# A change to a kernel

A Trainium2 kernel in Tile. Each change is traced through the code before it is run; then its result is given, and at the end why.

## The inputs

From the reference program:

~~~python
D_MODEL = 1024
BATCH = 1
SEQ = 512
DEPTH = 2
N_A = DEPTH // 2
N_B = DEPTH - N_A
MEM_LEN = 256
MEM_HEADS = 4
MEM_DH = D_MODEL // (2 * MEM_HEADS)
MEM_WIDTH = MEM_HEADS * MEM_DH
GLA_HEADS = 4
GLA_DV = D_MODEL // (2 * GLA_HEADS)
GLA_DK = GLA_DV // 2
GLA_QK = GLA_HEADS * GLA_DK
GLA_V = GLA_HEADS * GLA_DV
GLA_RANK = 16
GLA_TAU = 16.0
GLA_CHUNK = 64
NSA_HEADS = 8
NSA_GROUPS = 2
NSA_HPG = NSA_HEADS // NSA_GROUPS
NSA_DH = D_MODEL // (2 * NSA_HEADS)
NSA_WIDTH = NSA_HEADS * NSA_DH
KV_WIDTH = NSA_GROUPS * NSA_DH
CMP_BLOCK = 32
CMP_STRIDE = 16
CMP_HIDDEN = 256
SEL_BLOCK = 64
SEL_TOPN = 16
WINDOW = 512
Q_BLOCK = 128
FFN_DIM = ((8 * D_MODEL // 3 + 127) // 128) * 128
CONV_WIDTH = 3
EPS = 1e-6
A_PROJ = 2 * GLA_QK + 2 * GLA_V + GLA_RANK + MEM_WIDTH
B_PROJ = NSA_WIDTH + 3 * NSA_HEADS + MEM_WIDTH
SHARED_KV_PROJ = 6 * KV_WIDTH
F32 = jnp.float32
DEPTH_2 = 1
D_MIX = D_MODEL
SC_WIDTH = D_MIX // 4
SC_GROUPS = 4
SC_KERNEL = 3
GDN_WIDTH = D_MIX // 2
def setup_inputs(seed=0):
    out = dict(first_inputs(seed))
    for name, value in second_inputs(seed + 1).items():
        if name != "x":
            out[name + "_2"] = value
    return out
def setup_inputs(seed=0):
    import zlib
    import numpy as np
    out = dict(_drawn_inputs(seed))
    spreads = {}
    factors = {'g_mem': 8.0,
     'conv_b': 6.011,
     'a_b_alpha': 8.0,
     'a_g_head': 4.194,
     'g_kv': 8.0,
     'pe_k': 8.0,
     'w_norm_mix_2': 2.681,
     'w_gdn_norm_2': 28.567,
     'w_norm_ffn_2': 12.223,
     'w_norm_final_2': 7.743,
     'g_ffn': 3.217,
     'pe_v': 8.0}
    for name, (base, spread) in spreads.items():
        noise = np.random.default_rng([zlib.crc32(name.encode()), seed]).standard_normal(out[name].shape)
        drawn = base * np.exp(spread * noise) if base else spread * noise
        out[name] = __import__('jax').numpy.asarray(drawn.astype(out[name].dtype))
    for name, factor in factors.items():
        out[name] = (out[name] * factor).astype(out[name].dtype)
    return out
~~~

## The kernel

This version passes the check below. Parts that the changes do not touch are left out, as marked.

~~~python
import math
from contextlib import contextmanager
import numpy as np
import concourse.bacc as bacc
import concourse.bass as bass
import concourse.tile as tile
from concourse import mybir
from concourse.bass_utils import run_bass_kernel_spmd
F32 = mybir.dt.float32
F32R = mybir.dt.float32r
AF = mybir.ActivationFunctionType
ALU = mybir.AluOpType
AX = mybir.AxisListType
PSUM = bass.MemoryType.PSUM
P = 128
T = 512
D = 1024
KC = 8
FF = 2816
NJ = FF // P
EPS = 1e-6
CHUNKS = ((0, 6), (6, 12), (12, 17), (17, 22))
NEG = -1.0e30
def unit_list():
    u = []
    full = tuple(range(KC))
    def f(key, src, l, cols):
        u.append((key, src, l, full, cols, P))
    def t(key, src, l, cols):
        u.append((key + (0,), src, l, (0, 1, 2, 3), cols, len(cols)))
        u.append((key + (1,), src, l, (4, 5, 6, 7), cols, len(cols)))
# ... lines 32 to 83 left out
def unit_map():
    m, off = {}, 0
    for key, src, l, kcs, cols, width in unit_list():
        m[key] = (off, len(kcs), width)
        off += P * len(kcs) * width
    return m, off
VEC = (("gmix", 16), ("gffn", 16), ("gmem", 16), ("gkv", 8), ("gfin", 8), ("wn2", 8), ("wf2", 8),
       ("wfin2", 8), ("cw", 132), ("cb", 44), ("fc2", 132), ("sconv", 6), ("gconv", 48),
       ("ghead", 1), ("gdnn", 1), ("pek", 16), ("pev", 16), ("alog", 16), ("dtb", 16))
CST = (("ident", 128), ("masks", 1024), ("tri", 128), ("strict", 128), ("nlow", 128),
       ("nones", 128), ("negm", 128))
CPH = (("mlev", 1152), ("alibi", 512), ("cdist", 128), ("qsc", 4))
SMALL = (("walpha", 256), ("wck2", 128), ("wcv2", 128))
def offsets(spec):
    m, o = {}, 0
    for n, w in spec:
        m[n] = (o, w)
        o += w
    return m, o
def constants():
# ... lines 104 to 106 left out
    masks = np.zeros((P, 8, P))
    mlev = np.zeros((P, 9, P))
    for l in range(7):
        h = 64 >> l
        blk, up = i // (2 * h), (i // h) % 2
        masks[:, l] = (blk[:, None] == blk[None, :]) & (up[:, None] == 0) & (up[None, :] == 1)
        mid = blk * 2 * h + h
        a = i[:, None]
        hi = (a >= mid[None, :]) & (a <= i[None, :]) & (up[None, :] == 1)
        lo = (a > i[None, :]) & (a < mid[None, :]) & (up[None, :] == 0)
        mlev[:, l] = (hi | lo) / 16.0
    masks[:, 7] = np.eye(P)
    mlev[:, 7] = (i[:, None] <= i[None, :]) / 16.0
    mlev[:, 8] = (i[:, None] > i[None, :]) / 16.0
    c["masks"], c["mlev"] = masks.reshape(P, -1), mlev.reshape(P, -1)
    c["tri"] = i[:, None] <= i[None, :]
    c["strict"] = i[:, None] < i[None, :]
# ... lines 124 to 134 left out
    c["qsc"] = 0.125 * 2.0 ** (np.arange(4)[None, :] + 4 * (i[:, None] >= 64) + 1.0)
    cat = lambda spec: np.concatenate([np.asarray(c[n], np.float32).reshape(P, w) for n, w in spec], axis=1)
    return cat(CST), cat(CPH)
def layout(inp):
# ... lines 139 to 142 left out
    wp = np.zeros(total, np.float32)
    for key, src, l, kcs, cols, width in unit_list():
        w = x[src] if l is None else x[src][l]
        off = m[key][0]
        v = wp[off:off + P * len(kcs) * width].reshape(P, len(kcs), width)
        v[:, :, :len(cols)] = w.reshape(-1, P, w.shape[-1])[list(kcs)][:, :, cols].transpose(1, 0, 2)
    col = lambda a: np.asarray(a, np.float32).reshape(-1, P).T
    rep = lambda a: np.broadcast_to(np.tile(np.asarray(a, np.float32).reshape(-1), 4)[None, :], (P, 16))
    pe = lambda a: a.reshape(16, P).T
    vec = {"gmix": col(x["g_mix"]), "gffn": col(x["g_ffn"]), "gmem": col(x["g_mem"]), "gkv": col(x["g_kv"]),
# ... lines 153 to 156 left out
           "pev": pe(x["pe_v"]), "alog": rep(x["gdn_a_log_2"]), "dtb": rep(x["gdn_dt_bias_2"])}
    vec = np.concatenate([vec[n].reshape(P, w) for n, w in VEC], axis=1)
    wal = np.zeros((P, 256), np.float32)
    wal[:16] = x["a_w_alpha"][0]
    wal[16] = x["a_b_alpha"][0]
    w2 = lambda a: a.reshape(2, P, 64).transpose(1, 0, 2).reshape(P, P)
    small = np.concatenate([wal, w2(x["w_ck2"]), w2(x["w_cv2"])], axis=1)
    ck = lambda a: a.reshape(4, 4, P, 256).transpose(0, 2, 1, 3).reshape(4, P, 1024)
    wc1 = np.stack([ck(x["w_ck1"]), ck(x["w_cv1"])])
# ... lines 166 to 169 left out
    return {k: np.ascontiguousarray(v, dtype=np.float32) for k, v in out.items()}
class Net:
    def __init__(self, tc, ins, out):
        self.tc, self.nc, self.ins, self.out = tc, tc.nc, ins, out
        nc = self.nc
        self.V, self.A, self.G, self.PE = nc.vector, nc.scalar, nc.gpsimd, nc.tensor
        self.umap = unit_map()[0]
        self.voff, self.nv = offsets(VEC)
        self.coff, self.ncst = offsets(CST)
        self.n = 0
        self.flip = 0
        pool = lambda name, bufs, **k: tc.tile_pool(name=name, bufs=bufs, **k)
        self.pools = (pool("keep", 1), pool("wpool", 3), pool("xr", 16), pool("tiny", 6))
        self.stag, self.ptag = "s", "aux"
    def __enter__(self):
        self.keep, self.wpool, self.xr, self.tiny = [p.__enter__() for p in self.pools]
        return self
    def __exit__(self, *a):
        for p in reversed(self.pools):
            p.__exit__(*a)
    @contextmanager
    def phase(self, name, sbuf, psum):
        self.sbufs, self.pbufs = sbuf, psum
        with self.tc.tile_pool(name=name + "_s", bufs=1, reuse_waits="tile") as self.scr, \
                self.tc.tile_pool(name=name + "_p", bufs=1, space=PSUM, reuse_waits="tile") as self.ps:
            yield
    @contextmanager
    def stream(self, stag, ptag):
        old = self.stag, self.ptag
        self.stag, self.ptag = stag, ptag
        yield
        self.stag, self.ptag = old
    def on(self, stag, ptag, gen):
        it = iter(gen)
        while True:
            with self.stream(stag, ptag):
                try:
                    next(it)
                except StopIteration as e:
                    return e.value
            yield
    def name(self, s):
        self.n += 1
        return f"{s}{self.n}"
    def s(self, shape=(P, T), tag=None, bufs=None):
        tag = tag or self.stag
        return self.scr.tile(list(shape), F32, tag=tag, name=self.name(tag), bufs=bufs or self.sbufs[tag])
    def r(self, shape=(P, T), tag=None, bufs=None):
        return self.s(shape, tag, bufs).bitcast(F32R)
    def xsplit(self, src, gain):
        h = self.xr.tile([P, T], F32R, tag="xr", name=self.name("xh"))
        l = self.xr.tile([P, T], F32R, tag="xr", name=self.name("xl"))
        return self.split(src, gain, pair=(h, l))
    def t(self, shape, tag="t", bufs=None):
        tag = self.stag + tag
        return self.tiny.tile(list(shape), F32, tag=tag, name=self.name(tag), bufs=bufs)
    def p(self, shape=(P, T), tag=None):
        tag = tag or self.ptag
        return self.ps.tile(list(shape), F32, tag=tag, name=self.name(tag), bufs=self.pbufs[tag])
    def mm(self):
        return self.p(tag="mm")
    def v(self, name, i=0, n=1):
        o = self.voff[name][0] + i
        return self.vec[:, o:o + n]
    def c(self, name):
        o, w = self.coff[name]
        return self.cst[:, o:o + w]
    def phase_const(self, name):
        o, w = offsets(CPH)[0][name]
        t = self.s((P, w), "c_" + name, 1)
        self.nc.sync.dma_start(out=t, in_=self.ins["cph"][:, o:o + w])
        return t
    def setup(self):
        nc, sync = self.nc, self.nc.sync
        self.x = [self.keep.tile([P, T], F32, name=f"x{k}") for k in range(KC)]
        self.vec = self.keep.tile([P, self.nv], F32, name="vec")
        self.small = self.keep.tile([P, 512], F32, name="small")
        self.cst = self.keep.tile([P, self.ncst], F32, name="cst")
        sync.dma_start(out=self.vec, in_=self.ins["vec"])
        for k in range(KC):
            (sync if k % 2 else nc.scalar).dma_start(out=self.x[k], in_=self.ins["xT"][k])
        self.A.dma_start(out=self.cst, in_=self.ins["cst"])
        self.A.dma_start(out=self.small, in_=self.ins["small"])
        self.ident = self.c("ident")
        self.masks = self.c("masks").rearrange("p (l t) -> p l t", l=8)
        self.ones = self.keep.tile([P, 1], F32, name="ones")
        self.G.memset(self.ones, 1.0)
    def weights(self, *key):
        off, nk, width = self.umap[key]
        n = nk * width
        raw = self.wpool.tile([P, 1024], F32, tag="raw", name=self.name("raw"), bufs=4)
        hi = self.wpool.tile([P, 1024], F32R, tag="whi", name=self.name("whi"), bufs=3)
        lo = self.wpool.tile([P, 1024], F32R, tag="wlo", name=self.name("wlo"), bufs=3)
        self.nc.sync.dma_start(out=raw[:, :n], in_=self.ins["wp"][off:off + P * n].rearrange("(p n) -> p n", p=P))
        self.A.activation(out=hi[:, :n], in_=raw[:, :n], func=AF.Copy)
        self.V.tensor_tensor(out=lo[:, :n], in0=raw[:, :n], in1=hi[:, :n].bitcast(F32), op=ALU.subtract)
        view = lambda t: t[:, :n].rearrange("p (k w) -> p k w", k=nk)
        return view(hi), view(lo)
    def acc3(self, out, wh, wl, xh, xl, first, last):
        mm = self.PE.matmul
        mm(out=out, lhsT=wh, rhs=xh, start=first, stop=False)
        mm(out=out, lhsT=wh, rhs=xl, start=False, stop=False)
        mm(out=out, lhsT=wl, rhs=xh, start=False, stop=last)
    def proj(self, key, xs, n=T):
        wh, wl = self.weights(*key)
        ps = self.mm()
        nk = wh.shape[1]
        for k in range(nk):
            self.acc3(ps[:, :n], wh[:, k], wl[:, k], xs[k][0], xs[k][1], k == 0, k == nk - 1)
        return ps
    def proj_tok(self, key, xs, nt):
        ps = [self.p((P, 2, 256), tag="mm") for _ in range(nt // 2)]
# ... lines 282 to 295 left out
    def split(self, src, gain=None, n=T, lo_eng=None, pair=None):
        h, l = pair or (self.r()[:, :n], self.r()[:, :n])
        if gain is None:
            self.A.activation(out=h, in_=src, func=AF.Copy)
            (lo_eng or self.V).tensor_tensor(out=l, in0=src, in1=h.bitcast(F32), op=ALU.subtract)
        else:
            self.A.activation(out=h, in_=src, func=AF.Copy, scale=gain)
            self.V.scalar_tensor_tensor(out=l, in0=src, scalar=gain, in1=h.bitcast(F32), op0=ALU.mult,
                                        op1=ALU.subtract)
        return h, l
    def table(self):
        self.tc.keep_in_program_order(self.nc.scalar.preload_act_table_set("natural_log_exp_and_others"))
    def sigmoid(self, out, src):
        self.A.activation(out=out, in_=src, func=AF.Abs)
        self.A.activation(out=out, in_=out, func=AF.Exp, scale=-1.0)
        self.A.activation(out=out, in_=out, func=AF.Ln, bias=1.0)
        self.V.scalar_tensor_tensor(out=out, in0=src, scalar=0.0, in1=out, op0=ALU.min, op1=ALU.subtract)
        self.A.activation(out=out, in_=out, func=AF.Exp)
    def silu(self, x, eng=None):
        g = self.s(x.shape)
        self.sigmoid(g, x)
        (eng or self.V).tensor_tensor(out=x, in0=x, in1=g, op=ALU.mult)
    def rsqrt(self, src, shape, scale, eps):
        v, y, w = self.t(shape, "rs_v"), self.t(shape, "rs_y"), self.t(shape, "rs_w")
        self.V.tensor_scalar(out=v, in0=src, scalar1=scale, scalar2=eps, op0=ALU.mult, op1=ALU.add)
        self.A.activation(out=w, in_=v, func=AF.Ln)
        self.A.activation(out=y, in_=w, func=AF.Exp, scale=-0.5)
        self.V.tensor_tensor(out=w, in0=y, in1=y, op=ALU.mult)
        self.V.tensor_tensor(out=w, in0=w, in1=v, op=ALU.mult)
        self.V.tensor_scalar(out=w, in0=w, scalar1=-0.5, scalar2=1.5, op0=ALU.mult, op1=ALU.add)
        o = self.t(shape, "rs_o", bufs=8)
        self.V.tensor_tensor(out=o, in0=y, in1=w, op=ALU.mult)
        return o
    def bcast(self, cols, ps=None):
        ps = self.p() if ps is None else ps
        for t, c in enumerate(cols):
            self.PE.transpose(ps[:, t * P:(t + 1) * P], c.to_broadcast([P, P]), self.ident)
        return ps
    def square_sum(self, tiles, scales=None, n=T, adds=None):
        acc = None
# ... lines 336 to 347 left out
    def col_sum(self, acc, n=T):
        ps = self.p()
        for t in range(n // P):
            self.PE.matmul(out=ps[:, t:t + 1], lhsT=acc[:, t * P:(t + 1) * P], rhs=self.ones, start=True, stop=True)
        return ps[:, :n // P]
    def rstd(self, acc, n=T):
        return self.rsqrt(self.col_sum(acc, n), [P, n // P], 1.0 / D, EPS)
    def spread(self, rs, n=T):
        ps = self.bcast([rs[:, t:t + 1] for t in range(n // P)])
        R = self.s()[:, :n]
        self.V.tensor_copy(R, ps[:, :n])
        return R
    def row_rstd(self, sqs, scale, eps):
        n = len(sqs)
        ps = self.p()
        for i, q in enumerate(sqs):
            for t in range(4):
                self.PE.matmul(out=ps[:, t * n + i:t * n + i + 1], lhsT=q[:, t * P:(t + 1) * P], rhs=self.ones,
                               start=True, stop=True)
        return self.rsqrt(ps[:, :4 * n], [P, 4 * n], scale, eps)
    def stack(self, src, g, n=T):
        a, b = slice(64 * g, 64 * g + 64), slice(64 - 64 * g, 128 - 64 * g)
        o = self.r()[:, :n]
        self.A.activation(out=o[a], in_=src[a], func=AF.Copy)
        self.V.tensor_tensor(out=o[b], in0=src[a], in1=o[a].bitcast(F32), op=ALU.subtract)
        return o
    def twice(self, src, g, h, l):
        a, b = slice(64 * g, 64 * g + 64), slice(64 - 64 * g, 128 - 64 * g)
        self.A.activation(out=h[a], in_=src[a], func=AF.Copy)
        self.V.tensor_tensor(out=l[a], in0=src[a], in1=h[a].bitcast(F32), op=ALU.subtract)
        self.A.activation(out=h[b], in_=src[a], func=AF.Copy)
        self.V.tensor_copy(l[b], l[a].bitcast(F32))
    def mem_kv(self, l):
        M = 256
        xs = []
        acc = None
# ... lines 384 to 402 left out
        if l == 0:
            self.G.tensor_tensor(out=acc[:, :M], in0=acc[:, :M], in1=acc[:, M:], op=ALU.add)
            self.mem_rs = self.keep.tile([P, 2], F32, name="mem_rs")
            self.V.tensor_copy(self.mem_rs, self.rstd(acc, M))
            self.mem_R = self.keep.tile([P, M], F32, name="mem_R")
# ... lines 408 to 423 left out
    def mem_head(self, h, q, mk, mv):
        M = 256
        kT = mk[h // 2][:, h % 2]
        pt = [self.s(), self.s()]
        for half in range(2):
            ps = self.p((P, 2, M))
            mx, sm = self.t([P, 2], "mx"), self.t([P, 2], "sm")
            for i in range(2):
                t = 2 * half + i
                self.PE.matmul(out=ps[:, i], lhsT=q[:, t * P:(t + 1) * P], rhs=kT, start=True, stop=True)
            self.V.tensor_reduce(out=mx, in_=ps, axis=AX.X, op=ALU.max, negate=True)
            e = self.s((P, 2, M))
            for i in range(2):
# ... lines 437 to 446 left out
            for m in range(2):
                self.V.tensor_copy(pt[m][:, half * M:(half + 1) * M], pp[:, m])
        po = self.p()
        for m in range(2):
            self.PE.matmul(out=po, lhsT=mv[m][:, h * P:(h + 1) * P], rhs=pt[m], start=m == 0, stop=m == 1)
        return self.split(po)
    def mem_attend(self, l, name, xs, R):
        mk, mv = yield from self.mem_kv(l)
        out = []
        for h in range(4):
            ps = self.proj((name, h), xs)
            q = self.s()
            self.V.scalar_tensor_tensor(out=q, in0=ps, scalar=P ** -0.5, in1=R, op0=ALU.mult, op1=ALU.mult)
            yield
            out.append(self.mem_head(h, q, mk, mv))
            yield
        return out
    def gla(self, xs, R, rs):
        V, A, G, PE = self.V, self.A, self.G, self.PE
        ident = self.ident
        ps = self.proj(("galr",), xs)
        alr = self.s()[:32]
        G.memset(alr, 1.0)
        V.tensor_tensor(out=alr[:16], in0=ps[:16], in1=R[:16], op=ALU.mult)
        q, k = [], []
        for i in range(2):
            ps = self.proj(("gq", i), xs)
            q.append(self.s())
            V.scalar_tensor_tensor(out=q[i], in0=ps, scalar=0.125, in1=R, op0=ALU.mult, op1=ALU.mult)
            ps = self.proj(("gk", i), xs)
            k.append(self.s())
            V.tensor_tensor(out=k[i], in0=ps, in1=R, op=ALU.mult)
        la = []
        wal = self.small[:17, 0:256]
        for half in range(2):
# ... lines 482 to 490 left out
            h, lo = self.r((P, 2, 256)), self.r((P, 2, 256))
            A.activation(out=h, in_=e, func=AF.Copy)
            V.tensor_tensor(out=lo, in0=e, in1=h.bitcast(F32), op=ALU.subtract)
            la += [(h[:, i], lo[:, i]) for i in range(2)]
        ml = self.s((P, 9, P), "E").rearrange("p l t -> p (l t)")
        o, w = offsets(CPH)[0]["mlev"]
        self.nc.sync.dma_start(out=ml, in_=self.ins["cph"][:, o:o + w])
        mlev = self.scr.tile([P, 1152], F32R, tag="mlev", name="mlev", bufs=1)
        V.tensor_copy(mlev, ml)
        v = [self.s() for _ in range(4)]
        for i in range(2):
            pss = self.proj_tok(("gv", i), xs, 4)
            for t in range(4):
                A.activation(out=v[t][:, i * 256:(i + 1) * 256], in_=pss[t // 2][:, t % 2], func=AF.Copy,
                             scale=rs[:, t:t + 1])
        yield
        outs, rss = [], []
        for p in range(2):
            S = None
            po = [self.p(tag="acc") for _ in range(2)]
            for t in range(4):
                tok = slice(t * P, (t + 1) * P)
                E = self.s((P, 9, P), "E")
                el = self.t([P, 1], "el")
                for g in range(3):
                    ps = self.p((P, 3, P))
                    rhs = mlev[:, g * 384:(g + 1) * 384]
                    sl = slice(p * P, (p + 1) * P)
                    PE.matmul(out=ps, lhsT=la[t][0][:, sl], rhs=rhs, start=True, stop=False)
                    PE.matmul(out=ps, lhsT=la[t][1][:, sl], rhs=rhs, start=False, stop=True)
                    A.activation(out=E[:, 3 * g:3 * g + 3], in_=ps, func=AF.Exp)
                V.tensor_copy(el, E[:, 7, P - 1:])
                for l in range(7):
                    h = 64 >> l
                    f = lambda ap: ap.rearrange("p (b u h) -> p b u h", u=2, h=h)
                    e = f(E[:, l])
                    V.tensor_tensor(out=e[:, :, 1], in0=e[:, :, 1], in1=f(q[p][:, tok])[:, :, 1], op=ALU.mult)
                    G.tensor_tensor(out=e[:, :, 0], in0=e[:, :, 0], in1=f(k[p][:, tok])[:, :, 0], op=ALU.mult)
                V.tensor_tensor(out=E[:, 7], in0=E[:, 7], in1=q[p][:, tok], op=ALU.mult)
                V.tensor_tensor(out=E[:, 8], in0=E[:, 8], in1=k[p][:, tok], op=ALU.mult)
                for hh in range(2):
                    rows = slice(64 * hh, 64 * hh + 64)
                    hd = 2 * p + hh
                    am = self.s((P, 8, P), "am")
                    for g in range(2):
                        ps = self.p((P, 4, P))
                        for l in range(4):
                            lv = 4 * g + l
                            a, b = (E[rows, lv],) * 2 if lv < 7 else (k[p][rows, tok], q[p][rows, tok])
                            PE.matmul(out=ps[:, l], lhsT=a, rhs=b, start=True, stop=True)
                        V.tensor_tensor(out=am[:, 4 * g:4 * g + 4], in0=ps, in1=self.masks[:, 4 * g:4 * g + 4],
                                        op=ALU.mult)
                    G.tensor_tensor(out=am[:, 0:4], in0=am[:, 0:4], in1=am[:, 4:8], op=ALU.add)
                    G.tensor_tensor(out=am[:, 0:2], in0=am[:, 0:2], in1=am[:, 2:4], op=ALU.add)
                    G.tensor_tensor(out=am[:, 0], in0=am[:, 0], in1=am[:, 1], op=ALU.add)
                    o = po[hh][:, tok]
                    PE.matmul(out=o, lhsT=v[t][:, hd * P:(hd + 1) * P], rhs=am[:, 0], start=True, stop=S is None)
                    if S is not None:
                        PE.matmul(out=o, lhsT=S[rows], rhs=E[rows, 7], start=False, stop=True)
                if t == 3:
                    break
                pk = self.p((P, P))
                PE.transpose(pk, E[:, 8], ident)
                kt = self.s((P, P), "kt", 2)
                A.activation(out=kt, in_=pk, func=AF.Copy)
                pS = self.p((P, P))
                for hh in range(2):
                    rows = slice(64 * hh, 64 * hh + 64)
                    hd = 2 * p + hh
                    PE.matmul(out=pS[rows], lhsT=kt[:, rows], rhs=v[t][:, hd * P:(hd + 1) * P], start=True, stop=True)
                Sn = self.s((P, P), "S", 3)
                if S is None:
                    V.tensor_copy(Sn, pS)
                else:
                    V.scalar_tensor_tensor(out=Sn, in0=S, scalar=el, in1=pS, op0=ALU.mult, op1=ALU.add)
                S = Sn
                yield
            sqs = []
            for hh in range(2):
                o, sq = self.s(), self.s()
                A.activation(out=sq, in_=po[hh], func=AF.Square)
                V.tensor_copy(o, po[hh])
                outs.append(o)
                sqs.append(sq)
            rss.append(self.row_rstd(sqs, 1.0 / P, EPS))
            yield
        return outs, rss
    def gated_norm(self, outs, cols, gain, gates):
        cat = []
        for h in range(4):
            pb = self.bcast(cols[h])
            o = outs[h]
            self.V.scalar_tensor_tensor(out=o, in0=o, scalar=gain, in1=pb, op0=ALU.mult, op1=ALU.mult)
            self.V.tensor_tensor(out=o, in0=o, in1=gates[h], op=ALU.mult)
            cat.append(self.split(o, lo_eng=self.G))
        return cat
    def silu_gates(self, name, xs, R):
        out = []
        for i in range(4):
            ps = self.proj((name, i), xs)
            z = self.s()
            self.V.tensor_tensor(out=z, in0=ps, in1=R, op=ALU.mult)
            self.silu(z, self.G)
            out.append(z)
            yield
        return out
    def fill_a(self, xs, R):
        m = yield from self.mem_attend(0, "amq", xs, R)
        yield from self.add_proj("ao", 0, m)
        return (yield from self.silu_gates("gr", xs, R))
    def fill_b(self, xs, R):
        m = yield from self.mem_attend(1, "bmq", xs, R)
        yield from self.add_proj("bo", 0, m)
    def merge(self, *gens, rates=None):
        out, live = [None] * len(gens), list(range(len(gens)))
        while live:
            for i in list(live):
                for _ in range(rates[i] if rates else 1):
                    try:
                        next(gens[i])
                    except StopIteration as e:
                        out[i] = e.value
                        live.remove(i)
                        break
        return out
    def add_proj(self, name, part, cat, done=None):
        for u in range(4):
            wh, wl = self.weights(name, part, u)
            for i in range(2):
                o = 2 * u + i
                ps = self.mm()
                c = slice(i * P, (i + 1) * P)
                for k in range(4):
                    self.acc3(ps, wh[:, k, c], wl[:, k, c], cat[k][0], cat[k][1], k == 0, k == 3)
                self.V.tensor_tensor(out=self.x[o], in0=self.x[o], in1=ps, op=ALU.add)
                if done is not None:
                    done(o)
            yield
    def conv(self, src, taps, width, bias=None, out=None):
        V = self.V
        o = self.s() if out is None else out
        if bias is None:
            V.tensor_scalar(out=o, in0=src[:, 0:T], scalar1=taps(0), scalar2=None, op0=ALU.mult)
        else:
            V.tensor_scalar(out=o, in0=src[:, 0:T], scalar1=taps(0), scalar2=bias, op0=ALU.mult, op1=ALU.add)
        for j in range(1, width):
            V.scalar_tensor_tensor(out=o, in0=src[:, j:j + T], scalar=taps(j), in1=o, op0=ALU.mult, op1=ALU.add)
        return o
    def padded(self, ps, R, width):
        w = width - 1
        t = self.s((P, 520), "pad")
        self.G.memset(t[:, 0:w], 0.0)
        self.V.tensor_tensor(out=t[:, w:w + T], in0=ps, in1=R, op=ALU.mult)
        return t[:, :w + T]
    def ffn(self, b, xs, R, done):
        V, A, G = self.V, self.A, self.G
        def pair(j):
            pa = self.proj(("up", b, j, 0), xs)
            pad = self.padded(pa, R, 3)
            if b < 2:
                c = self.conv(pad, lambda i: self.v("cw", (3 * b + i) * NJ + j), 3, self.v("cb", b * NJ + j))
            else:
                c = self.conv(pad, lambda i: self.v("fc2", 2 * NJ * i + j), 3)
            A.activation(out=c, in_=c, func=AF.Silu)
            pb = self.proj(("up", b, j, 1), xs)
            if b < 2:
                G.tensor_tensor(out=c, in0=c, in1=R, op=ALU.mult)
                V.tensor_tensor(out=c, in0=pb, in1=c, op=ALU.mult)
            else:
                pad = self.padded(pb, R, 3)
                w = self.conv(pad, lambda i: self.v("fc2", 2 * NJ * i + NJ + j), 3)
                G.tensor_tensor(out=c, in0=c, in1=w, op=ALU.mult)
            return self.split(c, lo_eng=self.G)
        def down(ci, gs):
            for o in range(KC):
                ps = self.proj(("dn", b, ci, o), gs)
                V.tensor_tensor(out=self.x[o], in0=self.x[o], in1=ps, op=ALU.add)
                if ci == len(CHUNKS) - 1:
                    done(o)
        held = None
        for ci, (j0, j1) in enumerate(CHUNKS):
            gs = [pair(j0)]
            if held is not None:
                down(*held)
            gs += [pair(j) for j in range(j0 + 1, j1)]
            held = (ci, gs)
        down(*held)
    def feeder(self, gains, square=True, sq_scale=None):
        st = {"xs": [[] for _ in gains], "acc": None}
        def done(o):
            for i, g in enumerate(gains):
                st["xs"][i].append(self.xsplit(self.x[o], g(o)))
            if not square:
                return
            sq = self.s()
            if sq_scale is None:
                self.A.activation(out=sq, in_=self.x[o], func=AF.Square)
            else:
                self.A.activation(out=sq, in_=self.x[o], func=AF.Square, scale=sq_scale(o))
            if st["acc"] is None:
                st["acc"] = sq
            else:
                self.G.tensor_tensor(out=st["acc"], in0=st["acc"], in1=sq, op=ALU.add)
        return st, done
    def compress(self, kv):
        V, A, PE = self.V, self.A, self.PE
        flat = []
        for src, pe in zip(kv, ("pek", "pev")):
            F = [self.s((P, 8, 64)) for _ in range(2)]
# ... lines 700 to 710 left out
        for u in range(4):
            w = []
            for i in range(2):
                w.append(self.wpool.tile([P, 4, 256], F32, tag="raw", name=self.name("raw"), bufs=4))
# ... lines 715 to 720 left out
        hT = []
# ... lines 722 to 739 left out
    def nsa(self, xs, R, rs):
        V, A, G, PE = self.V, self.A, self.G, self.PE
# ... lines 742 to 762 left out
        VSW = self.s((P, 4, 256), "VSW")
# ... lines 764 to 781 left out
        VC = self.s((64, 64), "VC", 1)
        V.tensor_copy(VC, pv)
        yield
        ps = self.proj(("gl",), xs)
        glr = self.s()
        V.tensor_tensor(out=glr[:24], in0=ps[:24], in1=R[:24], op=ALU.mult)
# ... lines 788 to 790 left out
        gates = self.s((P, 4, 8, 3), "gates", 1)
# ... lines 792 to 794 left out
        def scores(j, Q, qt):
# ... lines 796 to 834 left out
            return ec, es
        def values(qt, ec, es, po):
            tok = slice(qt * P, qt * P + P)
            pt = self.p((64, P), "tp")
# ... lines 839 to 860 left out
        for j in range(4):
# ... lines 862 to 864 left out
            Q = [self.stack(t, hh) for hh in range(2)]
# ... lines 866 to 893 left out
    def stick(self, xs, R, rs):
        V, A, G, PE = self.V, self.A, self.G, self.PE
        low = self.keep.tile([P, 2, P], F32R, name="low")
# ... lines 897 to 955 left out
    def gdn_gates(self, xs, R):
        V, A, PE = self.V, self.A, self.PE
        ps = self.proj(("gab",), xs)
        row = self.s()
        V.tensor_tensor(out=row[:8], in0=ps[:8], in1=R[:8], op=ALU.mult)
# ... lines 961 to 963 left out
        k = lambda n: self.keep.tile([P, 16], F32, name=n)
        f = lambda ap: ap.rearrange("p (c h) -> p c h", c=4)
        x, g, e, beta = k("g_x"), k("g_g"), k("g_e"), k("g_beta")
        V.tensor_tensor(out=f(x), in0=pt[:, :, 0:4], in1=f(self.v("dtb", 0, 16)), op=ALU.add)
        A.activation(out=e, in_=x, func=AF.Abs)
        A.activation(out=e, in_=e, func=AF.Exp, scale=-1.0)
        A.activation(out=e, in_=e, func=AF.Ln, bias=1.0)
        V.scalar_tensor_tensor(out=x, in0=x, scalar=0.0, in1=e, op0=ALU.max, op1=ALU.add)
        A.activation(out=g, in_=self.v("alog", 0, 16), func=AF.Exp)
        V.scalar_tensor_tensor(out=g, in0=x, scalar=-1.0, in1=g, op0=ALU.mult, op1=ALU.mult)
# ... lines 974 to 977 left out
        PE.matmul(out=pc[:, 0], lhsT=self.c("tri"), rhs=g, start=True, stop=True)
        PE.matmul(out=pc[:, 1], lhsT=self.c("nones"), rhs=g, start=True, stop=True)
        Gc, nG, eG, tot, tail = k("g_c"), k("g_n"), k("g_eg"), k("g_tot"), k("g_tail")
        V.tensor_copy(Gc, pc[:, 0])
        V.tensor_scalar(out=nG, in0=pc[:, 0], scalar1=-1.0, scalar2=None, op0=ALU.mult)
        V.scalar_tensor_tensor(out=tail, in0=pc[:, 1], scalar=-1.0, in1=nG, op0=ALU.mult, op1=ALU.add)
        A.activation(out=tail, in_=tail, func=AF.Exp)
        A.activation(out=tot, in_=pc[:, 1], func=AF.Exp, scale=-1.0)
        A.activation(out=eG, in_=Gc, func=AF.Exp)
        V.tensor_tensor(out=eG, in0=eG, in1=beta, op=ALU.mult)
        return Gc, nG, eG, tot, tail, beta
    def gdn_head(self, h, xs, R, gt):
        V, A, G, PE = self.V, self.A, self.G, self.PE
# ... lines 991 to 1003 left out
        sq = []
# ... lines 1005 to 1008 left out
        rs = self.row_rstd(sq, 1.0, EPS)
        yield
        pb = self.bcast([rs[:, 2 * t:2 * t + 1] for t in range(4)])
        V.scalar_tensor_tensor(out=q, in0=q, scalar=P ** -0.5, in1=pb, op0=ALU.mult, op1=ALU.mult)
        pb = self.bcast([rs[:, 2 * t + 1:2 * t + 2] for t in range(4)])
        V.tensor_tensor(out=k, in0=k, in1=pb, op=ALU.mult)
        pb = self.bcast([col(beta, c) for c in range(4)])
        kb = self.s()
        V.tensor_tensor(out=kb, in0=k, in1=pb, op=ALU.mult)
        pg = self.bcast([col(Gc, c) for c in range(4)])
        DT, eg = self.s(), self.s()
        A.activation(out=eg, in_=pg, func=AF.Exp)
# ... lines 1021 to 1024 left out
        A.activation(out=DT, in_=DT, func=AF.Exp)
        yield
        hf = lambda: [self.s((P, 256), "h") for _ in range(2)]
        U, AT = hf(), self.s()
        ps = self.p()
# ... lines 1030 to 1036 left out
        two = lambda f: [f(slice(c * P, c * P + P)) for c in range(2)]
        W = hf()
# ... lines 1039 to 1042 left out
        tok = []
# ... lines 1044 to 1063 left out
        kt, vt = tok
        Wb, wT = hf(), hf()
        row = lambda a, i: a[:, h::4][:, 2 * i:2 * i + 2].unsqueeze(2).to_broadcast([P, 2, P])
        for i in range(2):
            V.tensor_tensor(out=c2(Wb[i]), in0=c2(W[i]), in1=row(beta, i), op=ALU.mult)
            G.tensor_tensor(out=c2(W[i]), in0=c2(W[i]), in1=row(beG, i), op=ALU.mult)
            pw = self.p((P, 256))
            two(lambda s: PE.matmul(out=pw[:, s], lhsT=kt[:, 256 * i + s.start:256 * i + s.stop], rhs=W[i][:, s],
                                    start=True, stop=True))
            A.activation(out=wT[i], in_=pw, func=AF.Copy, scale=-1.0)
        yield
        S = None
        po = self.p(tag="acc")
        for c in range(4):
            s = slice(c * P, c * P + P)
            s2 = slice(c % 2 * P, c % 2 * P + P)
            pn = self.p((P, P))
            PE.matmul(out=pn, lhsT=Wb[c // 2][:, s2], rhs=vt[:, s], start=True, stop=S is None)
            if S is not None:
                PE.matmul(out=pn, lhsT=wT[c // 2][:, s2], rhs=S, start=False, stop=True)
            vn = self.s((P, P), "vn")
            V.tensor_copy(vn, pn)
            if c < 3:
                vs = self.s((P, P), "vn")
                A.activation(out=vs, in_=pn, func=AF.Copy, scale=col(tail, c))
            yield
            if c < 3:
                pS = self.p((P, P))
                PE.matmul(out=pS, lhsT=kt[:, s], rhs=vs, start=True, stop=True)
                Sn = self.s((P, P), "S")
                if S is None:
                    V.tensor_copy(Sn, pS)
                else:
                    V.scalar_tensor_tensor(out=Sn, in0=S, scalar=col(tot, c), in1=pS, op0=ALU.mult, op1=ALU.add)
            PE.matmul(out=po[:, s], lhsT=vn, rhs=AT[:, s], start=True, stop=S is None)
            if S is not None:
                PE.matmul(out=po[:, s], lhsT=S, rhs=eg[:, s], start=False, stop=True)
            S = Sn
            yield
        o, sq = self.s(), self.s()
        A.activation(out=sq, in_=po, func=AF.Square)
        V.tensor_copy(o, po)
        rs = self.row_rstd([sq], 1.0 / P, EPS)
        return o, [rs[:, t:t + 1] for t in range(4)]
    def gdn_rest(self, k, v, q, eg, DT, AT, out):
        four = lambda f: [f(slice(c * P, c * P + P)) for c in range(4)]
        ps = self.p()
        four(lambda sl: self.PE.matmul(out=ps[:, sl], lhsT=k[:, sl], rhs=q[:, sl], start=True, stop=True))
        self.V.tensor_tensor(out=AT, in0=ps, in1=DT, op=ALU.mult)
        self.G.tensor_tensor(out=eg, in0=eg, in1=q, op=ALU.mult)
        yield
        for a in (k, v):
            ps = self.p()
            four(lambda sl: self.PE.transpose(ps[:, sl], a[:, sl], self.ident))
            out.append(self.s())
            self.A.activation(out=out[-1], in_=ps, func=AF.Copy)
            yield
    def heads(self, xs, R, gt, lag):
# ... lines 1122 to 1130 left out
                        live.discard(h)
            tick += 1
            yield
        return out
    def fill_c(self, xs, R, rs):
        a = yield from self.stick(xs, R, rs)
        b = yield from self.short_conv(xs, R)
        yield from self.add_proj("mo", 0, b + a)
        return (yield from self.silu_gates("dz", xs, R))
    def run(self):
        V = self.V
        seq = lambda g: self.merge(g)[0]
        with self.phase("a", {"s": 22, "f": 15, "E": 3, "am": 2}, {"mm": 3, "aux": 3, "acc": 2}):
            self.setup()
            self.table()
            st, done = self.feeder([lambda o: self.v("gmix", o)])
            for o in range(KC):
                done(o)
            xs = st["xs"][0]
            rs = self.rstd(st["acc"])
            R = self.spread(rs)
            (outs, rss), gates = self.merge(self.gla(xs, R, rs), self.on("f", "mm", self.fill_a(xs, R)), rates=(1, 3))
            cols = [[rss[h // 2][:, 2 * t + h % 2:2 * t + h % 2 + 1] for t in range(4)] for h in range(4)]
            cat = self.gated_norm(outs, cols, self.v("ghead"), gates)
            st, done = self.feeder([lambda o: self.v("gffn", o)])
            seq(self.add_proj("ao", 1, cat, done))
            rs = self.rstd(st["acc"])
        ffn = {"s": 44, "pad": 4}, {"mm": 6, "aux": 2}
        with self.phase("af", *ffn):
            R = self.spread(rs)
            xs = st["xs"][0]
            st, done = self.feeder([lambda o: self.v("gmix", 8 + o)])
            self.ffn(0, xs, R, done)
            self.table()
            rs = self.rstd(st["acc"])
        with self.phase("b", {"s": 29, "f": 13, "KS": 4, "VSW": 1, "hT": 3},
                        {"mm": 2, "S": 2, "tp": 2, "acc": 1, "aux": 1}):
            R = self.spread(rs)
            xs = st["xs"][0]
            ocat, _ = self.merge(self.nsa(xs, R, rs), self.on("f", "mm", self.fill_b(xs, R)), rates=(1, 1))
            st, done = self.feeder([lambda o: self.v("gffn", 8 + o)])
            seq(self.add_proj("bo", 1, ocat, done))
            rs = self.rstd(st["acc"])
        with self.phase("bf", *ffn):
            R = self.spread(rs)
            gw = self.t([P, 8], "gw", 1)
            V.tensor_tensor(out=gw, in0=self.v("gfin", 0, 8), in1=self.v("wn2", 0, 8), op=ALU.mult)
            xs = st["xs"][0]
            st, done0 = self.feeder([lambda o: gw[:, o:o + 1]])
            st2, done1 = self.feeder([], sq_scale=lambda o: self.v("gfin", o))
            def both(o):
                done0(o)
                done1(o)
# ... lines 1184 to 1189 left out
            V.tensor_tensor(out=t1, in0=t1, in1=ss, op=ALU.mult)
            r2 = self.rsqrt(t1, [P, 4], 1.0 / D, EPS)
            V.tensor_tensor(out=t2, in0=r1, in1=r2, op=ALU.mult)
        sb = {"s": 16, "f": 11, "pad": 3, "sv": 4, "vn": 4, "S": 2, "h": 16}
        for j in range(4):
            sb.update({f"e{j}": 1, f"z{j}": 1, f"m{j}": 2})
        with self.phase("c", sb, {"mm": 3, "aux": 3, "acc": 1, "sacc": 1}):
            R1 = self.spread(r1)
            R = self.spread(t2)
# ... lines 1199 to 1202 left out
            gt = self.gdn_gates(xs, R)
            heads, gates = self.merge(self.heads(xs, R, gt, (0, 10, 20, 30)),
                                      self.on("f", "mm", self.fill_c(xs, R, t2)), rates=(1, 1))
            gcat = self.gated_norm([a[0] for a in heads], [a[1] for a in heads], self.v("gdnn"), gates)
            st, done = self.feeder([lambda o: self.v("wf2", o)])
            seq(self.add_proj("mo", 1, gcat, done))
            rs = self.rstd(st["acc"])
        with self.phase("cf", *ffn):
            R = self.spread(rs)
# ... lines 1212 to 1215 left out
            R = self.spread(self.rstd(st["acc"]))
# ... lines 1217 to 1221 left out
def body(tc, ins, out):
    with Net(tc, ins, out) as net:
        net.run()
def kernel(**inputs):
    arrays = layout(inputs)
    nc = bacc.Bacc("TRN2", target_bir_lowering=False, num_devices=1)
    ins = {n: nc.dram_tensor(n, a.shape, mybir.dt.from_np(a.dtype), kind="ExternalInput").ap()
           for n, a in arrays.items()}
    out = nc.dram_tensor("yT", (KC, P, T), F32, kind="ExternalOutput").ap()
    with tile.TileContext(nc) as tc:
        body(tc, ins, out)
    r = run_bass_kernel_spmd(nc, [arrays], core_ids=[0])
    return np.ascontiguousarray(np.asarray(r.results[0]["yT"]).reshape(D, T).T)[None]
~~~

## The check

Each version is built for the chip and then run in the instruction-level simulator with its race detector on. The run must end, and the outputs must be finite and agree with the reference within bounds. A version can fail by a data race, a semaphore race, a deadlock, NaN or inf, wrong values, a read of memory that it has not written, or a refusal by the build. The simulator fills memory that was never written with NaN and refuses most reads of bytes that still belong to an earlier tile. Tile gives a tile its slot at its first write; tiles of one tag take their slots in the order in which the code first writes them, while other ready work may be reordered; a deadlock over slots is found when the kernel is built. The race detector takes semaphore waits and drains, with what follows from them, as order. Queue order serves between TensorE's matmuls and transposes, except in the row-tile case below; on another engine it does not order a compute instruction's write after an earlier compute instruction's read, whatever the distance. It also counts as data races, when nothing orders them, two engines on one PSUM bank and 32-partition quadrant, reads included; two matmuls from different row tiles of one tiling mode into one bank and quadrant; and two Pool instructions in which different Q7 cores both read or both write the same 16 partitions, the cores being counted from each operand's start partition. A wait on an engine's compute instruction covers its earlier compute instructions. Most reads of SBUF or PSUM bytes last written under another tensor's name are refused, padding included.

## Change 1, to the kernel above

~~~diff
--- before.py
+++ after.py
@@ -179,7 +179,7 @@
         self.n = 0
         self.flip = 0
         pool = lambda name, bufs, **k: tc.tile_pool(name=name, bufs=bufs, **k)
-        self.pools = (pool("keep", 1), pool("wpool", 3), pool("xr", 16), pool("tiny", 6))
+        self.pools = (pool("keep", 1), pool("wpool", 3), pool("xr", 16), pool("tiny", 4))
         self.stag, self.ptag = "s", "aux"
     def __enter__(self):
         self.keep, self.wpool, self.xr, self.tiny = [p.__enter__() for p in self.pools]
@@ -504,12 +504,13 @@
                 A.activation(out=v[t][:, i * 256:(i + 1) * 256], in_=pss[t // 2][:, t % 2], func=AF.Copy,
                              scale=rs[:, t:t + 1])
         yield
-        outs, rss = [], []
-        for p in range(2):
-            S = None
-            po = [self.p(tag="acc") for _ in range(2)]
-            for t in range(4):
-                tok = slice(t * P, (t + 1) * P)
+        S = [None, None]
+        out = self.s((P, 4, T), "go")
+        for t in range(4):
+            tok = slice(t * P, (t + 1) * P)
+            po = [self.p((P, 2, P), "acc") for _ in range(2)]
+            Es, els = [], []
+            for p in range(2):
                 E = self.s((P, 9, P), "E")
                 el = self.t([P, 1], "el")
                 for g in range(3):
@@ -528,53 +529,53 @@
                     G.tensor_tensor(out=e[:, :, 0], in0=e[:, :, 0], in1=f(k[p][:, tok])[:, :, 0], op=ALU.mult)
                 V.tensor_tensor(out=E[:, 7], in0=E[:, 7], in1=q[p][:, tok], op=ALU.mult)
                 V.tensor_tensor(out=E[:, 8], in0=E[:, 8], in1=k[p][:, tok], op=ALU.mult)
-                for hh in range(2):
-                    rows = slice(64 * hh, 64 * hh + 64)
-                    hd = 2 * p + hh
-                    am = self.s((P, 8, P), "am")
-                    for g in range(2):
-                        ps = self.p((P, 4, P))
-                        for l in range(4):
-                            lv = 4 * g + l
-                            a, b = (E[rows, lv],) * 2 if lv < 7 else (k[p][rows, tok], q[p][rows, tok])
-                            PE.matmul(out=ps[:, l], lhsT=a, rhs=b, start=True, stop=True)
-                        V.tensor_tensor(out=am[:, 4 * g:4 * g + 4], in0=ps, in1=self.masks[:, 4 * g:4 * g + 4],
-                                        op=ALU.mult)
-                    G.tensor_tensor(out=am[:, 0:4], in0=am[:, 0:4], in1=am[:, 4:8], op=ALU.add)
-                    G.tensor_tensor(out=am[:, 0:2], in0=am[:, 0:2], in1=am[:, 2:4], op=ALU.add)
-                    G.tensor_tensor(out=am[:, 0], in0=am[:, 0], in1=am[:, 1], op=ALU.add)
-                    o = po[hh][:, tok]
-                    PE.matmul(out=o, lhsT=v[t][:, hd * P:(hd + 1) * P], rhs=am[:, 0], start=True, stop=S is None)
-                    if S is not None:
-                        PE.matmul(out=o, lhsT=S[rows], rhs=E[rows, 7], start=False, stop=True)
-                if t == 3:
-                    break
+                Es.append(E)
+                els.append(el)
+                yield
+            for hd in range(4):
+                p, hh = divmod(hd, 2)
+                E = Es[p]
+                rows = slice(64 * hh, 64 * hh + 64)
+                am = self.s((P, 8, P), "am")
+                for g in range(2):
+                    ps = self.p((P, 4, P))
+                    for l in range(4):
+                        lv = 4 * g + l
+                        a, b = (E[rows, lv],) * 2 if lv < 7 else (k[p][rows, tok], q[p][rows, tok])
+                        PE.matmul(out=ps[:, l], lhsT=a, rhs=b, start=True, stop=True)
+                    V.tensor_tensor(out=am[:, 4 * g:4 * g + 4], in0=ps, in1=self.masks[:, 4 * g:4 * g + 4], op=ALU.mult)
+                at = self.s((P, P), "at")
+                V.tensor_reduce(out=at, in_=am.rearrange("p l t -> p t l"), axis=AX.X, op=ALU.add)
+                o = po[hh][:, p]
+                PE.matmul(out=o, lhsT=v[t][:, hd * P:(hd + 1) * P], rhs=at, start=True, stop=t == 0)
+                if t:
+                    PE.matmul(out=o, lhsT=S[p][rows], rhs=E[rows, 7], start=False, stop=True)
+                if hh == 0 or t == 3:
+                    continue
                 pk = self.p((P, P))
                 PE.transpose(pk, E[:, 8], ident)
-                kt = self.s((P, P), "kt", 2)
+                kt = self.s((P, P), "kt")
                 A.activation(out=kt, in_=pk, func=AF.Copy)
                 pS = self.p((P, P))
-                for hh in range(2):
-                    rows = slice(64 * hh, 64 * hh + 64)
-                    hd = 2 * p + hh
-                    PE.matmul(out=pS[rows], lhsT=kt[:, rows], rhs=v[t][:, hd * P:(hd + 1) * P], start=True, stop=True)
-                Sn = self.s((P, P), "S", 3)
-                if S is None:
+                for i in range(2):
+                    PE.matmul(out=pS[64 * i:64 * i + 64], lhsT=kt[:, 64 * i:64 * i + 64],
+                              rhs=v[t][:, (2 * p + i) * P:(2 * p + i + 1) * P], start=True, stop=True)
+                Sn = self.s((P, P), "S")
+                if t == 0:
                     V.tensor_copy(Sn, pS)
                 else:
-                    V.scalar_tensor_tensor(out=Sn, in0=S, scalar=el, in1=pS, op0=ALU.mult, op1=ALU.add)
-                S = Sn
+                    V.scalar_tensor_tensor(out=Sn, in0=S[p], scalar=els[p], in1=pS, op0=ALU.mult, op1=ALU.add)
+                S[p] = Sn
                 yield
-            sqs = []
             for hh in range(2):
-                o, sq = self.s(), self.s()
-                A.activation(out=sq, in_=po[hh], func=AF.Square)
-                V.tensor_copy(o, po[hh])
-                outs.append(o)
-                sqs.append(sq)
-            rss.append(self.row_rstd(sqs, 1.0 / P, EPS))
-            yield
-        return outs, rss
+                A.activation(out=out[:, hh::2, tok], in_=po[hh], func=AF.Copy)
+        sqs = []
+        for h in range(4):
+            sq = self.s()
+            A.activation(out=sq, in_=out[:, h], func=AF.Square)
+            sqs.append(sq)
+        rs = self.row_rstd(sqs, 1.0 / P, EPS)
+        return [out[:, h] for h in range(4)], [[rs[:, 4 * t + h:4 * t + h + 1] for t in range(4)] for h in range(4)]
     def gated_norm(self, outs, cols, gain, gates):
         cat = []
         for h in range(4):
@@ -1140,7 +1141,7 @@
     def run(self):
         V = self.V
         seq = lambda g: self.merge(g)[0]
-        with self.phase("a", {"s": 22, "f": 15, "E": 3, "am": 2}, {"mm": 3, "aux": 3, "acc": 2}):
+        with self.phase("a", {"s": 18, "f": 14, "E": 3, "am": 2, "go": 1, "at": 2, "kt": 2, "S": 4}, {"mm": 3, "aux": 3, "acc": 2}):
             self.setup()
             self.table()
             st, done = self.feeder([lambda o: self.v("gmix", o)])
@@ -1149,8 +1150,7 @@
             xs = st["xs"][0]
             rs = self.rstd(st["acc"])
             R = self.spread(rs)
-            (outs, rss), gates = self.merge(self.gla(xs, R, rs), self.on("f", "mm", self.fill_a(xs, R)), rates=(1, 3))
-            cols = [[rss[h // 2][:, 2 * t + h % 2:2 * t + h % 2 + 1] for t in range(4)] for h in range(4)]
+            (outs, cols), gates = self.merge(self.gla(xs, R, rs), self.on("f", "mm", self.fill_a(xs, R)), rates=(1, 2))
             cat = self.gated_norm(outs, cols, self.v("ghead"), gates)
             st, done = self.feeder([lambda o: self.v("gffn", o)])
             seq(self.add_proj("ao", 1, cat, done))
@@ -1163,11 +1163,11 @@
             self.ffn(0, xs, R, done)
             self.table()
             rs = self.rstd(st["acc"])
-        with self.phase("b", {"s": 29, "f": 13, "KS": 4, "VSW": 1, "hT": 3},
+        with self.phase("b", {"s": 28, "f": 13, "KS": 4, "VSW": 1, "hT": 3},
                         {"mm": 2, "S": 2, "tp": 2, "acc": 1, "aux": 1}):
             R = self.spread(rs)
             xs = st["xs"][0]
-            ocat, _ = self.merge(self.nsa(xs, R, rs), self.on("f", "mm", self.fill_b(xs, R)), rates=(1, 1))
+            ocat, _ = self.merge(self.nsa(xs, R, rs), self.on("f", "mm", self.fill_b(xs, R)), rates=(2, 3))
             st, done = self.feeder([lambda o: self.v("gffn", 8 + o)])
             seq(self.add_proj("bo", 1, ocat, done))
             rs = self.rstd(st["acc"])
~~~

### Trace

1. Hunks in the diff's order.
- `tiny` default bufs 6 to 4: tags ending `rs_v`, `rs_y`, `rs_w`, `mx`, `sm`, `el`; `rs_o` keeps `bufs=8`.
- `gla` loops swapped: t outer, p inner. New `go` tile [P,4,T]; `po` becomes two [P,2,P] `acc` tiles per t.
- Head loop over hd 0..3. The Pool add tree becomes a VectorE `tensor_reduce` into tag `at`. State is `S[p]`; `kt` and `S` take bufs from the phase.
- ScalarE copies `po[hh]` into `out[:, hh::2, tok]`; four `sq` tiles; one `row_rstd` with n=4; `cols` built in `gla`.
- Phase a: `s` 22 to 18, `f` 15 to 14, new `go` 1, `at` 2, `kt` 2, `S` 4; rates (1,2).
- Phase b: `s` 29 to 28; rates (2,3).

2. Indices. `divmod(hd, 2)` gives hd0=(0,0), hd1=(0,1), hd2=(1,0), hd3=(1,1). `o = po[hh][:, p]` holds head 2p+hh. `out[:, hh::2, tok]` selects heads hh and hh+2, matching p=0,1. `row_rstd` writes column `t * n + i` = 4t+h, and `cols` reads `rs[:, 4 * t + h]`. All four t write every byte of `out` before `Square` reads `out[:, h]`. The mapping holds.

3. State order. At t=1, hd0 and hd1 both read `S[0][rows]`; the update comes after hd1's matmuls, since `if hh == 0 or t == 3: continue` skips it for hd0. `Sn` uses `els[p]` and `Es[p][:, 8]`. At t=3 no update happens, as before. `S` slots: t=0 writes two, t=1 reads them while writing a third and fourth; at most three live of 4.

4. PSUM accumulation in `po[hh]`. The Trainium skill, PSUM — Partial Sum Buffer, states that a first matmul clears the written-bits of the whole bank but not the data, and that matmuls complete in program order. For `po[0]` at t=2: hd0 start=True on columns 0..127, then accumulate; hd2 start=True on 128..255, then accumulate. The p=0 group is finished before the second start, so its data stays intact.

5. Row tiles. The state matmul into `po[0]` always uses rows 0..63, into `po[1]` rows 64..127; each tile is its own bank, so no bank sees two 64-row tiles. Across t, a slot's reuse waits on the ScalarE copy out of it. Score tiles `ps` each serve one hh. `pS[0:64]` and `pS[64:128]` are column tiles with K=128. ScalarE alone reads `po[hh]`, after its last matmul.

6. Operands. `tensor_reduce` reads SBUF `am` as "p t l" with steps 1 and 128 elements, partition in dim 0; all 8 levels are written by the two mask multiplies. The ScalarE write into `out` steps 1024 fp32 inside the row. PSUM banks: 3+3+2 = 8, each `acc` tile 1 KiB padded to a bank. Each is legal for its engine.

7. SBUF, phase a, bytes per partition. Old: s 22×2048 = 45056, f 15×2048 = 30720, E 13824, am 8192, mlev 4608, kt 1024, S 1536 = 104960. New: 36864 + 28672 + 13824 + 8192 + 4608 + go 8192 + at 1024 + kt 1024 + S 2048 = 104448. The phase shrinks by 512, and phase b by 2048.

8. Does `s` = 18 hold? Before the t loop: `feeder` squares, with `acc` released by `col_sum`. Live in `gla`: R 1, alr 1, q and k 4, `la` 4 (h, lo per half), temporaries of lines 482 to 490 (left out), v 4. Through the t loop: R+q+k+la+v = 13. After it, four `sq` while R is held for the gates: at most 17 even without releases. `gated_norm` splits take 8, the `feeder` squares 2 more once `gla` tiles are gone. The old code additionally held `outs` in `s`, now in `go`. The count closes under 18.

9. `E` = 3 and `am` = 2. Per t two `E` tiles live; t+1's first `E` takes the third, its second waits for `Es[0]` of t, whose last readers come earlier in code order. `ml` is released after the copy into `mlev`. `acc` of t+1 waits on the copies at the end of t, also earlier. No cycle forms here.

10. Does `f` = 14 hold? `fill_a` runs under tag `f`. In `mem_attend`, heads 0..2 each leave a `split` pair held until `add_proj`: 6 tiles. Head 3 adds q, `pt` 2, `e`, and at the end the split pair once q is released: 6+2+2 = 10, or 6+1+2+1 = 10 mid-head. `mk` is indexed `mk[h // 2]` and `mv[m]` for m in 0,1, so 2 each; their allocation is in left-out lines of `mem_kv`. With them in `f` the printed count is 14. The passing code runs the same `mem_attend` and `add_proj` in phase b with `"f": 13`, which disagrees with 14 held at once; so at least one of these tiles is not in `f` or is released earlier, and the peak of that path is at most 13. The l==0 extra, `acc` in `mem_kv` among it, comes before any head output exists. `silu_gates` needs 4 z plus g after `m` is consumed: 5. The tag closes at 14.

11. `tiny` at 4. `rsqrt` takes one each of v, y, w per call, all dead when `o` is written. `mx` and `sm` are one per half. `el`: two live per t; at t+1 two more, total 4 if none is released; at t=0 and t=3 `el` is never read. Tiny uses in `scores` and the t1, t2, r1 lines of `run` are left out. `rs_o` in phase a now sees fewer live tiles.

12. Interleaving. The streams share `mm`, `raw`, `whi`, `wlo`. `gla` holds no `mm` tile across a yield: its projections precede the first `yield`. `proj` in `mem_attend` is consumed into q before its yield. Gates read R, which is written earlier. In phase b the (2,3) rates change the write order of `mm` (2 slots) and the weight tags; whether `nsa` holds `mm` tiles across a yield, and its peak in `s` against 28, lie in left-out lines.

13. Removed Pool adds. Their waits went from the mask multiply to the matmul; Tile derives the new chain `am` to `at` to `rhs=at` from the accesses. `at` with 2 slots is read by the matmul right after its write. `gated_norm` works in place on `out[:, h]` with Pool reading whole 128-partition views in `split`, each core on its own partitions.

14. Weighing. The printed lines show no certain fault. The possible one is a slot deadlock at build time from `s` = 28 in phase b or `tiny` = 4, decided by left-out lines. The riskiest new access is the pair of groups in one `po[hh]` bank, closed by `start=False, stop=True` finishing p=0 before p=1 starts. The forecast is a pass, with deadlock the main alternative.

Verdict before the run: it passes the check (chance of passing: 64 in 100).

### Result

The version passed the check.

## Why change 1 passed

A near version failed with a data race:

~~~text
PsumBankConflict: PSUM bank conflict (core 0): PE WRITE(acc203_1189) and the earlier PE WRITE(acc203_1189) both use PSUM bank 7, partitions 0-31, and nothing orders them: the earlier instruction is PE instruction #646 and engine PE is only synchronized with PE instructions through #643. PSUM collision: two Tensor Engine matmuls from different row tiles (stationary operands at SBUF partitions 0 and 64, tiling mode 64x128) write the same PSUM bank quadrant (partitions 0-127 and 0-127) without ordering. The PE array runs different row tiles of one tiling mode concurrently; on trn2 this is NRT error 1004 (PSUM_COLLISION) at 4 or more fp32 columns per matmul and silently wrong sums at 1-2 columns [cut]
~~~

From that version to this one:

~~~diff
--- before.py
+++ after.py
@@ -509,5 +509,5 @@
         for t in range(4):
             tok = slice(t * P, (t + 1) * P)
-            po = self.p((P, 4, P), "acc")
+            po = [self.p((P, 2, P), "acc") for _ in range(2)]
             Es, els = [], []
             for p in range(2):
@@ -547,5 +547,5 @@
                 at = self.s((P, P), "at")
                 V.tensor_reduce(out=at, in_=am.rearrange("p l t -> p t l"), axis=AX.X, op=ALU.add)
-                o = po[:, hd]
+                o = po[hh][:, p]
                 PE.matmul(out=o, lhsT=v[t][:, hd * P:(hd + 1) * P], rhs=at, start=True, stop=t == 0)
                 if t:
@@ -568,5 +568,6 @@
                 S[p] = Sn
                 yield
-            A.activation(out=out[:, :, tok], in_=po, func=AF.Copy)
+            for hh in range(2):
+                A.activation(out=out[:, hh::2, tok], in_=po[hh], func=AF.Copy)
         sqs = []
         for h in range(4):
~~~

The riskiest place is the state matmul `PE.matmul(out=o, lhsT=S[p][rows], rhs=E[rows, 7], start=False, stop=True)`. Its operands start at partition 0 for hh=0 and at 64 for hh=1, so these are two row tiles. The new head loop issues them for hd 0..3 in turn.

The deciding rule is in the Trainium skill, PSUM — Partial Sum Buffer, and the message agrees with it: different row tiles of one tiling mode must not write one bank and quadrant unordered.

The near version used `po = self.p((P, 4, P), "acc")`, 4×128×4 = 2048 bytes, one bank, with `o = po[:, hd]`. Both row tiles wrote that bank. The message names `acc203_1189`, bank 7, stationary operands at partitions 0 and 64, mode 64x128: likely the state matmuls of an even and an odd head at t ≥ 1.

Here `po = [self.p((P, 2, P), "acc") for _ in range(2)]` and `o = po[hh][:, p]` give each row tile its own tile and bank. The copy `out[:, hh::2, tok]` restores head order. The original kernel was protected the same way, by `po[hh][:, tok]`. This version on a chip: not run.

The trace in hindsight. Step 5 decided it: "no bank sees two 64-row tiles".

Step 8 is false in "at most 17 even without releases". `alr` makes 14 with the 13, and four `sq` give 18, before the `feeder` squares and left-out temporaries; the count closes only with releases.

Steps 8, 10, 11 and 12 rested on left-out lines; step 10 inferred its peak from phase b's `"f": 13`.

The pass settles the slot doubts: `s` 28 with rates (2,3), `tiny` 4, `f` 14 and `s` 18 all build without deadlock. Step 14 ranked the written-bit groups as riskiest; the near version's failure points to the row tiles of step 5.

To carry over. When a loop rewrite packs several heads' outputs into one PSUM tile, check the start partition of each matmul's operands. Matmuls from different row tiles of one tiling mode, such as rows 0..63 and 64..127, must not write one bank and quadrant with nothing ordering them; separate PSUM tiles, as here, are one cure.
